# A change to a kernel

A Trainium2 kernel in raw Bass. Each change is traced through the code before it is run; then its result is given, and at the end why.

## The inputs

From the reference program:

~~~python
D_MODEL = 1024
BATCH = 1
SEQ = 256
DEPTH = 2
N_Q_HEADS = 8
N_KV_HEADS = 2
HEAD_DIM = 64
Q_GROUP = N_Q_HEADS // N_KV_HEADS
WINDOW = 128
BLOCK = 128
ROPE_THETA = 500000.0
ROT_DIM = HEAD_DIM // 4
ATTN_WIDTH = N_Q_HEADS * HEAD_DIM
KV_WIDTH = N_KV_HEADS * HEAD_DIM
NEG_INF = -1e30
CONV_WIDTH = D_MODEL // 2
CONV_K = 3
SSM_WIDTH = D_MODEL // 2
SSM_GROUP = 16
SSM_GROUPS = SSM_WIDTH // SSM_GROUP
SSM_STATE = 64
DT_MIN = 1e-3
DT_MAX = 1e-1
N_BRANCH = 3
GATE_WIDTH = N_BRANCH * D_MODEL
FFN_HIDDEN = -(-8 * D_MODEL // (3 * 256)) * 256
NORM_EPS = 1e-6
IN_SIZES = (ATTN_WIDTH, KV_WIDTH, KV_WIDTH, CONV_WIDTH, CONV_WIDTH, CONV_WIDTH, SSM_WIDTH, GATE_WIDTH)
IN_COLS = sum(IN_SIZES)
IN_SPLITS = tuple(int(v) for v in np.cumsum(IN_SIZES)[:-1])
EPS = 1e-6
CHUNK = 128
RET_HEADS = 4
RET_DK = 256
RET_DV = 512
RET_QK = RET_HEADS * RET_DK
RET_V = RET_HEADS * RET_DV
ROPE_BASE = 10000.0
SSD_INNER = 2 * D_MODEL
SSD_HEADDIM = 64
SSD_GROUPS = 4
SSD_STATE = 128
def setup_inputs(seed=0):
    out = dict(first_inputs(seed))
    for name, value in second_inputs(seed + 1).items():
        if name != "x":
            out[name + "_2"] = value
    return out
def setup_inputs(seed=0):
    import zlib
    import numpy as np
    out = dict(_drawn_inputs(seed))
    spreads = {}
    factors = {'b_gate': 5.222,
     'attn_sinks': 2.931,
     'ssm_a_re': 8.0,
     'ssm_b_re': 3.067,
     'ssm_b_im': 3.123,
     'ssm_c_re': 3.103,
     'ssm_c_im': 3.126,
     'conv_b_2': 2.879,
     'd_skip_2': 5.741,
     'ssd_norm_w_2': 3.835,
     'norm_ffn_w_2': 2.796,
     'final_norm_w_2': 2.89}
    for name, (base, spread) in spreads.items():
        noise = np.random.default_rng([zlib.crc32(name.encode()), seed]).standard_normal(out[name].shape)
        drawn = base * np.exp(spread * noise) if base else spread * noise
        out[name] = __import__('jax').numpy.asarray(drawn.astype(out[name].dtype))
    for name, factor in factors.items():
        out[name] = (out[name] * factor).astype(out[name].dtype)
    return out
~~~

## The kernel

This version passes the check below. Parts that the changes do not touch are left out, as marked.

~~~python
from contextlib import ExitStack
import concourse.bass as bass
from concourse import mybir
ALU = mybir.AluOpType
ACT = mybir.ActivationFunctionType
AX_X = mybir.AxisListType.X
F32 = mybir.dt.float32
F32R = mybir.dt.float32r
BF16 = mybir.dt.bfloat16
P = 128
T = 256
D = 1024
KD = D // P
DEPTH = 2
# ... lines 15 to 24 left out
SCORE_BANKS = 0, 1, 2
ROPE_BANKS = 2, 3, 0
N1 = 512 // P
STEP = 4
CH = T // STEP
PAIRS = 16
PC = 32
# ... lines 32 to 42 left out
SH, SP_, SG = 32, 64, 4
# ... lines 44 to 46 left out
P1 = {}
# ... lines 48 to 51 left out
    P1[_name] = (_at, _at + _n)
# ... lines 53 to 64 left out
for _name, _n in (("ones_d", P), ("ones_i", P), ("ident", P), ("g_mid", KD), ("g_final", KD),
                  ("rope_c", T), ("rope_s", T), ("rope_r", P), ("mask", TRI)):
# ... lines 67 to 83 left out
def raw_end(n):
    return V0 if n == 0 else U0
ORDER1 = (
    {
# ... lines 88 to 90 left out
        7: (("prep_d",), ("rope", 2)),
        9: (("scaled",),),
        10: (("rope_mul", 0),),
        12: (("out_table",),),
# ... lines 95 to 112 stand in the diff
        33: (("scores", 1), ("scores", 2)),
        34: (("mask", 1),),
        35: (("mask", 2), ("scores", 3), ("mask", 3), ("scores", 4)),
# ... lines 116 to 132 stand in the diff
        3: (("scaled",), ("h", 0), ("h", 1), ("h", 2), ("h", 3), ("lows",)),
# ... lines 134 to 149 stand in the diff
        25: (("rot", 3), ("scan",)),
        27: (("scores", 0), ("scores", 1)),
# ... lines 152 to 160 stand in the diff
        44: (("pv_lo", 0), ("pt", 1)),
        45: (("gelu_lo",), ("pt_copy", 1)),
        46: (("pv", 0), ("pv", 1), ("pv_copy", 0), ("pv_lo", 1)),
        47: (("pt", 2), ("pt", 3), ("pt_copy", 2), ("pt_copy", 3)),
        48: (("pv", 2), ("pv", 3), ("pv_copy", 1), ("pt", 4), ("pt", 5), ("pt_copy", 4), ("pt_copy", 5)),
        49: (("pv", 4), ("pv", 5), ("pt", 6), ("pt_copy", 6), ("pt", 7), ("pt_copy", 7), ("pv_lo", 2),
            ("pv_copy", 2)),
        50: (("pv_lo", 3), ("pv", 6), ("pv", 7), ("pv_copy", 3)),
# ... lines 169 to 220 left out
    after = {0: ("mean",), 1: ("roots",), 2: ("tok",), 3: ("h", 0), 4: ("h", 1), 5: ("h", 2), 6: ("h", 3), 7: ("lows",),
             8: ("plain",), 9: ("moved",), 10: ("dt",), 11: ("dt_copy",), 12: ("dt_rows",), 13: ("softplus",)}
# ... lines 223 to 260 left out
P_N = max(P1_N, P2_N)
C1_FIRST = C1["rope_c"][0]
def hybrid_kernel(nc, weights, x_t, p_d, c1_d, c2_d, decay_d, out_t):
    with ExitStack() as ctx:
        top = [16512]
        def place(name, shape, dtype=F32, at=None, lead=0):
            n = 4
            for v in shape[1:]:
                n *= v
            n += 4 * lead
            if at is None:
                at = top[0]
                top[0] += -(-n // 32) * 32
            assert at + n <= nc.sbuf_usable_end, (name, at + n)
            if lead:
                flat = nc.alloc_sbuf_tensor_at(name, [shape[0], n // 4], dtype, offset=at)
                return flat[:, lead:].rearrange("p (a b) -> p a b", a=shape[1])
            return nc.alloc_sbuf_tensor_at(name, shape, dtype, offset=at)
# ... lines 279 to 300 left out
        p_at = top[0]
        p1 = place("p1", [P, P_N])
        fac = place("fac", [P, 2 * STEP, PAIRS])
        arena = top[0]
        def in_arena(name, at, shape, dtype=F32, lead=0):
            return place(name, shape, dtype, arena + at, lead)
# ... lines 307 to 315 left out
        u = in_arena("u", 24576, [P, N1, STEP, CH])
# ... lines 317 to 320 left out
        tm = in_arena("tm", 55296, [P, 2, PAIRS * CH])
        xst = in_arena("xst", 63488, [P, 2, PAIRS, CH])
        cab = in_arena("cab", 71680, [P, 2, PAIRS, PC])
        turn = in_arena("turn", 75776, [P, 2, PAIRS, CH])
        decay = in_arena("decay", 83968, [P, PAIRS, CH])
        probt = in_arena("probt", 88064, [P, 2, TRI])
        vt = in_arena("vt", 88064, [P, T])
# ... lines 328 to 337 left out
        glu = in_arena("glu", 51200, [P, 2, 2 * T])
        yv = in_arena("yv", 34816, [P, N1, T])
        yv_hi = in_arena("yv_hi", 38912, [P, N1, T], F32R)
# ... lines 341 to 347 stand in the diff
        tiny = in_arena("tiny", 50240, [P, 32, PAIRS])
        sqm = in_arena("sqm", 88064, [P, KD, T])
        r1 = in_arena("r1", 96256, [P, T])
        m2 = in_arena("m2", 97280, [P, T])
        soft = place("soft", [P, 10, 2, HEADS], at=work_at + 4160)
# ... lines 353 to 387 left out
        def par1(name, a=0, b=None):
            lo, hi = P1[name]
            return p1[:, lo + a:hi if b is None else lo + b]
        def par2(name, a=0, b=None):
            lo, hi = P2[name]
# ... lines 393 to 399 left out
        def sem(name):
            return ctx.enter_context(nc.semaphore(name))
# ... lines 402 to 431 left out
        params = sem("params")
# ... lines 433 to 450 left out
        dve_step = sem("dve_step")
        dve_step2 = sem("dve_step2")
        a_prep = sem("a_prep")
        v_prep = sem("v_prep")
# ... lines 455 to 470 stand in the diff
        a_gelu = sem("a_gelu")
        v_yb = sem("v_yb")
        a_yshi = sem("a_yshi")
# ... lines 474 to 535 left out
        class Layer:
            def __init__(self, second, n):
                self.n = n
                self.slab = n * S2 + DEPTH * S1 if second else n * S1
                self.four = n * (T2 // 4) + DEPTH * (T1 // 4) if second else n * (T1 // 4)
                self.split = n + (DEPTH if second else 0)
                self.norm = 2 * self.split
                self.ffn = n * FF + (DEPTH * FF if second else 0)
        def wait_used(eng, at, i):
            eng.wait_ge(used, at.slab + (i + 1 + RING))
# ... lines 546 to 553 left out
        class Later:
            def __init__(self, at, it, slabs, tiles, ffn=0):
                self.n, self.norm, self.split, self.it = at.n, at.norm, at.split, it
                self.slab = at.slab + it * slabs
                self.four = at.four + it * (tiles // 4)
                self.ffn = at.ffn + it * ffn
        @block.sync
        def _(sp):
# ... lines 562 to 572 left out
            sp.dma_start(p1[:, 0:RATES], p_d[0, :, 0:RATES]).then_inc(vectors_in, 16)
            sp.dma_start(p1[:, RATES + 3 * PAIRS:], p_d[0, :, RATES + 3 * PAIRS:]).then_inc(params, 16)
# ... lines 575 to 592 left out
        def _(pool):
            nc.gpsimd.memset(zpad[:, :], 0.0).then_inc(pad_ok, 1)
            def square(at, b):
# ... lines 596 to 598 left out
                nc.gpsimd.tensor_tensor(sqz[:, b % 4, :], xs[:, b, :], xs[:, b, :], ALU.mult).then_inc(p_zsq, 1)
            def squares_sum(at, g):
                pool.wait_ge(p_zsq, at.n * 16 + (4 * g + 4))
                nc.gpsimd.tensor_tensor(sqz[:, 0:2, :], sqz[:, 0:2, :], sqz[:, 2:4, :], ALU.add).then_inc(p_zpair, 1)
                pool.wait_ge(p_zpair, at.n * 4 + (g + 1))
# ... lines 604 to 609 stand in the diff
                    for b in range(4 * g, 4 * g + 4):
                        square(at, b)
                    squares_sum(at, g)
        @block.tensor
        def _(pe):
# ... lines 615 to 636 left out
            def products(at, i, dst, col, width, ks, hi, lo, first=True, last=True, need=None):
# ... lines 638 to 684 left out
            def slab_k8(at, i, t, need=None, hi=h_hi, lo=h_lo):
                weights_of(at, i)
                bank(at, t)
                products(at, i, acc[t % 4][:, 0:T], 0, P, range(KD), hi, lo, need=need).then_inc(used, 1)
# ... lines 689 to 701 left out
            def slab_k4(at, i, t, hi, lo, need=None):
                weights_of(at, i)
                bank(at, t)
                part_k4(at, i, t, range(4), hi, lo, need).then_inc(used, 1)
# ... lines 706 to 720 left out
            def slabs_long(at, i, t, n, blocks, hi, lo, need=None):
                bank(at, t)
                for m in range(n):
# ... lines 724 to 727 left out
                    products(at, i + m, acc[t % 4][:, 0:T], 0, P, ks, hi, lo, m == 0, m == n - 1, need).then_inc(used, 1)
# ... lines 729 to 759 left out
                def act_ready(k):
                    pe.wait_ge(ff_lo, at.ffn + (k + 1))
                for n in range(KD):
                    slabs_long(at, so + 3 * n, to + n, 3, FF, f_hi, f_lo, act_ready if n == 0 else None)
# ... lines 764 to 770 stand in the diff
                        pe.wait_ge(a_v, at.n + 1)
                    else:
                        pe.wait_ge(v_rope, at.n * 5 + (3, 0, 4, 5)[g])
                else:
                    pe.wait_ge(a_bt, at.n * 8 + (g - 3))
                for k in range(4):
                    last = nc.tensor.transpose(mid[g % 4][:, k * P:(k + 1) * P],
                                               bs[part][:, first + k, :, :].rearrange("p i c -> p (i c)"), con1("ident"))
                last.then_inc(pe_tr, 1)
            def s5_lag(at):
                pe.wait_ge(a_bt, at.n * 8 + 5)
                if at.n == 0:
                    pe.wait_ge(v_prep, 3)
                for pair in range(PAIRS):
                    for i in range(1, STEP):
                        dst = mid[0][PC * i:PC * i + PC, pair * PC:(pair + 1) * PC]
                        mm(dst, bs[0][:, pair, i, :], cab[:, 0, pair, :], start=True, stop=False, tile_position=(0, PC * i))
                        last = mm(dst, bs[1][:, pair, i, :], cab[:, 1, pair, :], start=False, stop=True,
                                  tile_position=(0, PC * i))
                last.then_inc(pe_lag, 1)
            def s5_in(at, j):
# ... lines 792 to 797 left out
                for part in range(2):
                    for blk in range(N1):
                        cols = slice((part * N1 + blk) * CH, (part * N1 + blk + 1) * CH)
                        for c in range(4):
                            rows = slice(PC * c, PC * c + PC)
                            last = mm(mid[q][rows, cols], bt[:, part, 4 * blk + q, rows], u4[:, blk, q, 0:CH], start=True, stop=True,
                                      tile_position=(0, PC * c))
# ... lines 805 to 811 stand in the diff
                    for j in range(STEP):
                        for q in range(4):
                            pair = blk * 4 + q
                            at_col = (blk % 2) * T + j * CH
                            dst = mid[2 + blk // 2][PC * q:PC * q + PC, at_col:at_col + CH]
                            if j:
                                mm(dst, lag[:, pair, j - 1, :], u4[:, blk, q, 1:CH + 1], start=True, stop=False,
                                   tile_position=(0, PC * q))
                            re, im = (ce[part][:, pair, j - 1, :] if j else cab[:, part, pair, :] for part in range(2))
                            mm(dst, re, xst[:, 0, pair, :], start=j == 0, stop=False, tile_position=(0, PC * q))
                            last = mm(dst, im, xst[:, 1, pair, :], start=False, stop=True, tile_position=(0, PC * q))
# ... lines 823 to 833 left out
            def value_rows(at):
                wait_out(pe, at, V0)
                for r in range(2):
                    last = nc.tensor.transpose(mid[1][:, r * P:(r + 1) * P], vt[:, r * P:(r + 1) * P], con1("ident"))
                last.then_inc(pe_v, 1)
            def scores(at, h):
# ... lines 840 to 1113 left out
        def _(act):
# ... lines 1115 to 1161 left out
            def ffn(at, second):
# ... lines 1163 to 1179 left out
                if at.split + 1 < 2 * DEPTH:
                    act.dma_start(p1[:, :], p_d[at.split + 1, :, :]).then_inc(params, 16)
# ... lines 1182 to 1187 left out
                elif at.split + 1 < 2 * DEPTH:
                    act.wait_ge(params, 16 * (at.split + 2))
# ... lines 1190 to 1198 left out
                if at.split + 1 == 2 * DEPTH:
                    ln_exp()
                residual(at, second, KD - 1)
                if at.split + 1 < 2 * DEPTH:
# ... lines 1203 to 1205 left out
            def prep_c(at):
                act.wait_ge(v_prep, at.n * 3 + 1)
                nc.scalar.activation(tiny[:, 2, :], tiny[:, 1, :], ACT.Exp).then_inc(a_prep, 1)
                act.wait_ge(v_prep, at.n * 3 + 2)
                nc.scalar.activation(tiny[:, 26, :], tiny[:, 5, :], ACT.Sin).then_inc(a_prep, 1)
                nc.scalar.activation(tiny[:, 27, :], tiny[:, 6, :], ACT.Sin, bias=HALF_PI).then_inc(a_prep, 1)
            def power_zero(at):
                for part, name in enumerate(("b_re", "b_im")):
                    nc.scalar.copy(bs[part][:, :, STEP - 1, :],
                                   par1(name).rearrange("p (a c) -> p a c", a=PAIRS)).then_inc(a_power, 1)
            def spread(at, q):
# ... lines 1217 to 1220 left out
                for j in range(STEP):
                    r, k = (j - 1, 1) if j else (STEP - 1, 0)
                    last = nc.scalar.copy(u4[PC * r:PC * r + PC, :, q, k:k + CH], u[PC * q:PC * q + PC, :, j, :])
                last.then_inc(a_u4, 1)
            def turned_copy(at, g):
                part, first = g // 4, 4 * (g % 4)
# ... lines 1227 to 1233 stand in the diff
                                          mid[0][PC * row:PC * row + PC, :].rearrange("p (a c) -> p a c", a=PAIRS))
                last.then_inc(a_lag, 1)
            def softmax(at):
# ... lines 1237 to 1243 left out
            def gelu(at):
                nc.scalar.preload_act_table(ACT.Gelu_apprx_tanh)
                for blk in range(N1):
                    act.wait_ge(v_yb, at.n * N1 + (blk + 1))
                    nc.scalar.activation(ysg[:, blk, :].rearrange("p (k j) -> p k j", j=STEP),
# ... lines 1249 to 1301 left out
            act.dma_start(p1[:, RATES:RATES + 3 * PAIRS], p_d[0, :, RATES:RATES + 3 * PAIRS]).then_inc(rates_in, 16)
# ... lines 1303 to 1383 left out
            def roots(at, lo, hi):
                which = 0 if lo == 0 else 1
                ln_exp()
                act.wait_ge(v_rm, at.n * 4 + hi)
                nc.scalar.activation(rr[:, lo:hi, :], ms[:, lo:hi, :], ACT.Ln).then_inc(a_log2, 1)
                act.wait_ge(a_log2, at.n * 2 + (which + 1))
                nc.scalar.activation(rr[:, lo:hi, :], rr[:, lo:hi, :], ACT.Exp, scale=-0.5).then_inc(a_root2, 1)
# ... lines 1391 to 1504 left out
        def _(dve):
            tt, ts, stt = nc.vector.tensor_tensor, nc.vector.tensor_scalar, nc.vector.scalar_tensor_tensor
            copy = nc.vector.tensor_copy
            ADD, SUB, MUL, MAX, MIN = ALU.add, ALU.subtract, ALU.mult, ALU.max, ALU.min
            class Steps:
                def __init__(self):
                    self.n = 0
                    self.turned_back = self.scanned = None
                def next(self):
                    self.n += 1
                    return self.n
            def split(at, i):
                slot = i % RING
                dve.wait_ge(hi_done, at.slab + (i + 1))
                tt(w_lo[:, slot, :], w_raw[:, slot, :], w_hi[:, slot, :].bitcast(F32), SUB).then_inc(lo_v, 1)
            def gained(at, second, b):
# ... lines 1521 to 1523 left out
                stt(g_lo[:, b, :], x[:, b, :], gain, g_hi[:, b, :].bitcast(F32), MUL, SUB).then_inc(gain_lo, 1)
# ... lines 1525 to 1537 left out
            def scaled_first(j):
                a = slice(2 * j, 2 * j + 2)
                tt(work[:, a, :], xd[:, a, :], rinv[:, :].unsqueeze(1).to_broadcast([P, 2, T]), MUL).then_inc(hf_ok, 1)
            def low_h(at, j):
                dve.wait_ge(hhi_ok, at.split * 4 + (j + 1))
                a = slice(2 * j, 2 * j + 2)
                tt(h_lo[:, a, :], work[:, a, :], h_hi[:, a, :].bitcast(F32), SUB).then_inc(h_ok, 1)
            def raw(split_n, gain, b):
                dve.wait_ge(start_hi, split_n * KD + (b + 1))
                stt(g_lo[:, b, :], x[:, b, :], gain[:, b:b + 1], g_hi[:, b, :].bitcast(F32), MUL, SUB).then_inc(start_lo, 1)
# ... lines 1548 to 1603 left out
            def ffn(at, second, own=None):
# ... lines 1605 to 1610 left out
                def pair(now, first):
                    for b in range(2):
# ... lines 1613 to 1630 left out
                        tt(f_lo[:, k, :], f_prod[:, b:b + 1, :], f_hi[:, k, :].bitcast(F32), SUB).then_inc(ff_lo, 1)
# ... lines 1632 to 1634 left out
                if at.split + 1 < 2 * DEPTH:
                    dve.wait_ge(params, 16 * (at.split + 2))
                if at.split + 1 == DEPTH:
                    tt(gain2[:, :], p1[:, 0:KD], con1("g_mid"), MUL).then_inc(v_gain2, 1)
# ... lines 1639 to 1661 left out
            def prep(at, own):
                a_re, a_im = par1("a_re"), par1("a_im")
                dve.wait_ge(a_prep, at.n * 4 + 1)
                tt(tiny[:, 1, :], a_re, tiny[:, 0, :], MUL).then_inc(v_prep, 1)
# ... lines 1666 to 1678 left out
                stt(tiny[:, 6, :], tiny[:, 5, :], -1.0, tiny[:, 5, :], MUL, MIN).then_inc(v_prep, 1)
            def prep_c(at, own):
# ... lines 1681 to 1683 left out
                l_re, l_im = fac[:, 0, :], fac[:, 1, :]
# ... lines 1685 to 1698 left out
                tt(tiny[:, 12, :], l_re, l_im, MUL).then_inc(dve_step, 1)
                dve.wait_ge(dve_step, own.next())
            def prep_d(at, own):
                a_re, a_im = par1("a_re"), par1("a_im")
                l_re, l_im = fac[:, 0, :], fac[:, 1, :]
                l2_re, l2_im = fac[:, 2, :], fac[:, 3, :]
                nc.vector.memset(decay[:, :, 0:1], 0.0)
                copy(decay[:, :, 1:CH], tiny[:, 9, :].unsqueeze(2).to_broadcast([P, PAIRS, CH - 1]))
# ... lines 1707 to 1709 left out
                tt(l2_re, tiny[:, 10, :], tiny[:, 11, :], SUB)
                tt(l2_im, tiny[:, 12, :], tiny[:, 12, :], ADD).then_inc(dve_step, 1)
                dve.wait_ge(dve_step, own.next())
                tt(turn[:, 0, :, 0], tiny[:, 3, :], tiny[:, 4, :], SUB)
                tt(turn[:, 1, :, 0], tiny[:, 5, :], tiny[:, 5, :], ADD)
                tt(tiny[:, 6, :], l2_re, l_re, MUL)
                tt(tiny[:, 7, :], l2_im, l_im, MUL)
                tt(tiny[:, 8, :], l2_re, l_im, MUL)
                tt(tiny[:, 9, :], l2_im, l_re, MUL)
# ... lines 1719 to 1722 left out
                tt(fac[:, 4, :], tiny[:, 6, :], tiny[:, 7, :], SUB)
                tt(fac[:, 5, :], tiny[:, 8, :], tiny[:, 9, :], ADD)
                tt(fac[:, 6, :], tiny[:, 10, :], tiny[:, 11, :], SUB)
                tt(fac[:, 7, :], tiny[:, 12, :], tiny[:, 12, :], ADD)
# ... lines 1727 to 1733 stand in the diff
                tt(tiny[:, 21, :], tiny[:, 15, :], a_im, MUL).then_inc(dve_step, 1)
                dve.wait_ge(dve_step, own.next())
                tt(tiny[:, 22, :], tiny[:, 18, :], tiny[:, 19, :], ADD)
                tt(tiny[:, 23, :], tiny[:, 20, :], tiny[:, 21, :], SUB).then_inc(dve_step, 1)
# ... lines 1738 to 1741 left out
            def out_table(at, own):
                c_re = par1("c_re").rearrange("p (a c) -> p a c", a=PAIRS)
                c_im = par1("c_im").rearrange("p (a c) -> p a c", a=PAIRS)
                f_re = tiny[:, 24, :].unsqueeze(2).to_broadcast([P, PAIRS, PC])
                f_im = tiny[:, 25, :].unsqueeze(2).to_broadcast([P, PAIRS, PC])
                t0 = ptmp[:, 0, 0:PAIRS * PC].rearrange("p (a c) -> p a c", a=PAIRS)
                t1 = ptmp[:, 1, 0:PAIRS * PC].rearrange("p (a c) -> p a c", a=PAIRS)
                tt(cab[:, 0, :, :], c_re, f_re, MUL)
                tt(t0, c_im, f_im, MUL)
                tt(cab[:, 1, :, :], c_re, f_im, MUL)
                tt(t1, c_im, f_re, MUL).then_inc(dve_step, 1)
                dve.wait_ge(dve_step, own.next())
                tt(cab[:, 0, :, :], cab[:, 0, :, :], t0, SUB)
                stt(cab[:, 1, :, :], cab[:, 1, :, :], -1.0, t1, MUL, SUB).then_inc(v_prep, 1)
            def double(at, own, k):
                n = 1 << k
                if k == 0:
                    dve.wait_ge(v_prep, at.n * 3 + 3)
                old, new = turn[:, :, :, 0:n], turn[:, :, :, n:2 * n]
                cos_n, sin_n = (turn[:, part, :, n - 1:n].unsqueeze(1).to_broadcast([P, 2, PAIRS, n]) for part in range(2))
                t = ptmp[:, :, 0:PAIRS * n].rearrange("p r (a c) -> p r a c", a=PAIRS)
                tt(new, old, cos_n, MUL)
                tt(t, old, sin_n, MUL).then_inc(dve_step, 1)
                dve.wait_ge(dve_step, own.next())
# ... lines 1766 to 1799 stand in the diff
                tt(prob[:, 6, 0:T], con1("rope_s"), rinv[:, :], MUL).then_inc(dve_step, 1)
                dve.wait_ge(dve_step, own.next())
            def rope(at, own, b):
# ... lines 1803 to 1806 left out
                dve.wait_ge(dve_step, own.next())
                tt(qk[:, b, :], qk[:, b, :], prob[:, b, 0:T], ADD).then_inc(v_rope, 1)
            def rot(at, own, j):
# ... lines 1810 to 1815 stand in the diff
                t = tm[:, :, :].rearrange("p r (b q c) -> p r b q c", q=4, c=CH)[:, :, :, q, :]
                tt(z, bu, cos, MUL)
                tt(t, bu, sin, MUL).then_inc(v_rot, 1)
# ... lines 1819 to 1822 left out
                tt(flat[0], flat[0], tm[:, 1, :], ADD)
                tt(flat[1], flat[1], tm[:, 0, :], SUB).then_inc(dve_step, 1)
# ... lines 1825 to 1833 left out
            def turn_states(at, own):
                dve.wait_ge(dve_step, own.scanned)
                cos, sin = turn[:, 0, :, :], turn[:, 1, :, :]
                t0, t1 = (tm[:, part, :].rearrange("p (a c) -> p a c", a=PAIRS) for part in range(2))
# ... lines 1838 to 1842 left out
                tt(xst[:, 0, :, :], xst[:, 0, :, :], t0, SUB)
                tt(xst[:, 1, :, :], xst[:, 1, :, :], t1, ADD).then_inc(v_x, 1)
                dve.wait_ge(v_x, at.n + 1)
# ... lines 1846 to 1852 left out
            def scores(at, h):
                dve.wait_ge(pe_s, at.n * 8 + (h + 1))
                bank, mask = mid[SCORE_BANKS[h % 3]], con1("mask")
# ... lines 1856 to 1859 left out
            def maxima(at, own):
# ... lines 1861 to 1864 left out
                tt(soft[:, 4, :, :], sinks, soft[:, 1, :, :], SUB).then_inc(v_max, 1)
            def normalize(at, own):
# ... lines 1867 to 1869 left out
                nc.vector.reciprocal(soft[:, 8, :, :], soft[:, 7, :, :]).then_inc(dve_step, 1)
# ... lines 1871 to 1875 left out
            def attended(at, a):
                dve.wait_ge(a_ohi, at.n * 4 + (a + 1))
                tt(o_lo[:, a, :], mid[0][:, 0:T], o_hi[:, a, :].bitcast(F32), SUB).then_inc(v_olo, 1)
            def gelu(at):
                for blk in range(N1):
                    dve.wait_ge(a_yshi, at.n * N1 + (blk + 1))
                    tt(ys_lo[:, blk, :], ysg[:, blk, :], ys_hi[:, blk, :].bitcast(F32), SUB).then_inc(v_yslo, 1)
            def conv_lo(at, b):
                dve.wait_ge(a_chi, at.n * 4 + (b + 1))
                tt(cv_lo[:, b, :], cy[:, b % 2, :], cv_hi[:, b, :].bitcast(F32), SUB).then_inc(v_clo, 1)
            def glu_low(at, n):
                mine = slice(2 * n, 2 * n + 2)
                dve.wait_ge(a_yvhi, at.n * 2 + (n + 1))
                tt(yv_lo[:, mine, :], yv[:, mine, :], yv_hi[:, mine, :].bitcast(F32), SUB).then_inc(v_yvlo, 1)
            def mixed_low(at, n):
                mine = slice(2 * n, 2 * n + 2)
                dve.wait_ge(a_mhi, at.n * 4 + (n + 1))
                tt(h_lo[:, mine, :], work[:, mine, :], h_hi[:, mine, :].bitcast(F32), SUB).then_inc(v_mlo, 1)
            def first_slab(at, own, i):
# ... lines 1895 to 1897 left out
                if U0 <= i < raw_end(at.n):
                    wait_used(dve, at, i)
                    tt(u[:, i - U0, :, :].rearrange("p j k -> p k j"), bank[:, 0:T].rearrange("p (k j) -> p k j", j=STEP),
                       rinv[:, :].rearrange("p (k j) -> p k j", j=STEP), MUL).then_inc(out[i % 4], 1)
# ... lines 1902 to 1931 left out
                elif AO0 <= i < MX0:
                    n, g = (i - AO0, 0) if i < SO0 else (i - SO0, 16)
                    mine = slice(2 * n, 2 * n + 2)
# ... lines 1935 to 1939 left out
                    add = branch[:, n % 2, :].rearrange("p (b t) -> p b t", b=2)
# ... lines 1941 to 1943 left out
                    if g == 0:
                        wait_out(dve, at, CO0 + n)
                        tt(work[:, mine, :], work[:, mine, :], add, ADD).then_inc(dve_step, 1)
                        dve.wait_ge(dve_step, own.next())
                    else:
                        tt(work[:, mine, :], work[:, mine, :], add, ADD).then_inc(v_mg, 1)
                elif GL0 <= i < AO0:
                    n = i - GL0
                    mine = slice(2 * n, 2 * n + 2)
# ... lines 1953 to 1955 left out
                    tt(yv[:, mine, :], ysg[:, mine, :], glu[:, n, :].rearrange("p (b t) -> p b t", b=2), MUL).then_inc(v_yv, 1)
# ... lines 1957 to 1974 left out
            for j in range(4):
# ... lines 1976 to 1980 left out
                tt(g_lo[:, 2 * j:2 * j + 2, :], xd[:, 2 * j:2 * j + 2, :], g_hi[:, 2 * j:2 * j + 2, :].bitcast(F32),
                   SUB).then_inc(start_lo, 2)
# ... lines 1983 to 1988 left out
            for n in range(DEPTH):
                at = Layer(False, n)
                for task in tasks1(n):
# ... lines 1992 to 1996 left out
                    elif task[0] == "h":
                        if at.n:
                            scaled_x(at, p1[:, 0:KD], work, task[1])
# ... lines 2000 to 2007 left out
                        scaled_tables(own)
                    elif task[0] == "prep_d":
                        prep_d(at, own)
# ... lines 2011 to 2024 stand in the diff
                        rot(at, own, task[1])
                    elif task[0] == "turn":
                        turn_states(at, own)
# ... lines 2028 to 2031 left out
                    elif task[0] == "mask":
                        scores(at, task[1])
                    elif task[0] == "maxima":
                        maxima(at, own)
                    elif task[0] == "normalize":
                        normalize(at, own)
                    elif task[0] == "gelu_lo":
                        gelu(at)
                    elif task[0] == "pv_lo":
# ... lines 2041 to 2071 left out
            def dt(at, own):
                dve.wait_ge(pe_dt, at.n * 3 + 2)
                tt(dts[:, 0, :, :], mid[0][:, 0:2 * SH].rearrange("p (r h) -> p r h", r=2),
                   par2("dt_b").unsqueeze(1).to_broadcast([P, 2, SH]), ADD).then_inc(dve_step2, 1)
# ... lines 2076 to 2081 left out
                nc.vector.reciprocal(s2, s).then_inc(dve_step2, 1)
# ... lines 2083 to 2100 left out
            def dt_sums(at):
# ... lines 2102 to 2105 left out
                lo = sums[SH:2 * SH, :]
                tt(lo, mid[0][SH:2 * SH, P:P + T], lo.bitcast(F32), SUB).then_inc(v_dt, 1)
# ... lines 2108 to 2128 left out
            def roots(at, own, lo, hi):
                dve.wait_ge(a_root2, at.n * 2 + (1 if lo == 0 else 2))
# ... lines 2131 to 2163 left out
            def z_low(at, j):
                blk = Z_ORDER[j]
                dve.wait_ge(a_shi, at.n * 16 + (j + 1))
                tt(s_lo[:, blk, :], pr[:, j % 2, :], s_hi[:, blk, :].bitcast(F32), SUB).then_inc(v_slo, 1)
# ... lines 2168 to 2170 left out
            def low_r(at, b):
                dve.wait_ge(a_rhi, at.n * 16 + (b + 1))
                tt(r_lo[:, b, :], pr[:, b % 2, :], r_hi[:, b, :].bitcast(F32), SUB).then_inc(v_flo, 1)
            def second_slab(at, own, i):
# ... lines 2175 to 2201 left out
                elif SO_S + KD <= i < WO_S:
                    n, part = (i - SO_S - KD) // 2, (i - SO_S) % 2
                    if part == 1:
# ... lines 2205 to 2215 left out
                        tt(m_lo[:, n, :], work[:, n, :], m_hi[:, n, :].bitcast(F32), SUB).then_inc(v_mlo2, 1)
# ... lines 2217 to 2225 left out
            for n in range(DEPTH):
                at = Layer(True, n)
                for task in tasks2():
# ... lines 2229 to 2244 left out
                    elif task[0] == "lows":
# ... lines 2246 to 2248 left out
                        tt(wdt_lo[:, :, :], par2("w_dt").rearrange("p (k h) -> p k h", k=KD), wdt_hi[:, :, :].bitcast(F32),
                           SUB).then_inc(v_dt, 1)
# ... lines 2251 to 2290 left out
            for j in range(4):
                pair = slice(2 * j, 2 * j + 2)
                tt(work[:, pair, :], xg[:, pair, :], rinv[:, :].unsqueeze(1).to_broadcast([P, 2, T]), MUL).then_inc(hf_ok, 1)
def kernel(x, norm_mix, w_in, b_gate, attn_sinks, w_attn_o, conv_w, w_conv_o, ssm_a_re, ssm_a_im, ssm_b_re, ssm_b_im,
# ... lines 2295 to 2327 left out
    at = 0
    def push(part):
        nonlocal at
        part = part.reshape(-1, P, SLAB)
# ... lines 2332 to 2336 left out
    for n in range(DEPTH):
# ... lines 2338 to 2354 left out
        def put(name, value):
            lo, hi = P1[name]
# ... lines 2357 to 2378 left out
    for n in range(DEPTH):
# ... lines 2380 to 2385 left out
        for part in (xbc, g, z):
# ... lines 2387 to 2396 left out
        def put2(name, value):
            lo, hi = P2[name]
# ... lines 2399 to 2409 left out
    def put_c1(name, value):
        lo, hi = C1[name]
# ... lines 2412 to 2426 left out
    turn = np.zeros((P, P), f32)
# ... lines 2428 to 2457 left out
~~~

## The check

Each version is built for the chip and then run in the instruction-level simulator with its race detector on. The run must end, and the outputs must be finite and agree with the reference within bounds. A version can fail by a data race, a semaphore race, a deadlock, NaN or inf, wrong values, a read of memory that it has not written, or a refusal by the build. The simulator fills memory that was never written with NaN and refuses most reads of bytes that still belong to an earlier tile. The race detector takes semaphore waits and drains, with what follows from them, as order. Queue order serves between TensorE's matmuls and transposes, except in the row-tile case below; on another engine it does not order a compute instruction's write after an earlier compute instruction's read, whatever the distance. It also counts as data races, when nothing orders them, two engines on one PSUM bank and 32-partition quadrant, reads included; two matmuls from different row tiles of one tiling mode into one bank and quadrant; and two Pool instructions in which different Q7 cores both read or both write the same 16 partitions, the cores being counted from each operand's start partition. A wait on an engine's compute instruction covers its earlier compute instructions. Most reads of SBUF or PSUM bytes last written under another tensor's name are refused, padding included.

## Change 1, to the kernel above

~~~diff
--- before.py
+++ after.py
@@ -95,18 +95,14 @@
         14: (("power", 0),),
         15: (("rope", 3), ("rope_mul", 1)),
         17: (("rope", 4),),
-        18: (("double", 0), ("double", 1)),
         19: (("rope_mul", 2),),
-        21: (("vt",), ("vt_copy",), ("power", 1)),
+        21: (("vt",), ("vt_copy",)),
         22: (("rope_mul", 3), ("rope_mul", 4)),
         23: (("spread", 0),),
-        24: (("power", 2),),
-        26: (("power", 3), ("spread", 1), ("spread", 2), ("spread", 3)),
-        27: (("double", 2),),
-        28: (("tr", 0), ("tr", 1), ("tr", 2), ("tr", 3), ("tr", 4), ("double", 3), ("double", 4), ("tr", 5),
-            ("tr", 6), ("tr", 7), ("tr_copy", 0), ("tr_copy", 1), ("tr_copy", 2), ("tr_copy", 3), ("tr_copy", 4),
-            ("tr_copy", 5), ("tr_copy", 6), ("lag",), ("bu", 0), ("tr_copy", 7), ("lag_zero",), ("lag_copy", 0),
-            ("lag_copy", 1), ("double", 5), ("lag_copy", 2)),
+        26: (("spread", 1), ("spread", 2), ("spread", 3)),
+        28: (("tr", 0), ("tr", 1), ("tr", 2), ("tr", 3), ("tr", 4), ("tr", 5), ("tr", 6), ("tr", 7),
+            ("tr_copy", 0), ("tr_copy", 1), ("tr_copy", 2), ("tr_copy", 3), ("tr_copy", 4), ("tr_copy", 5),
+            ("tr_copy", 6), ("lag",), ("bu", 0), ("tr_copy", 7), ("lag_copy", 0), ("lag_copy", 1), ("lag_copy", 2)),
         29: (("bu", 1), ("rot", 0), ("bu", 2), ("bu", 3), ("rot", 1)),
         30: (("rot", 2), ("rot", 3)),
         31: (("scores", 0), ("mask", 0), ("scan",)),
@@ -116,17 +112,16 @@
         36: (("mask", 4), ("turn",), ("scores", 5)),
         38: (("scores", 6), ("scores", 7), ("mask", 5)),
         39: (("mask", 6), ("mask", 7)),
-        40: (("out_power", 1), ("maxima",)),
-        41: (("out_power", 2),),
-        42: (("out_power", 3), ("softmax",), ("normalize",)),
+        40: (("maxima",),),
+        42: (("softmax",), ("normalize",)),
         45: (("cx",), ("ssm_y",), ("gelu",), ("pt", 0)),
         46: (("pt", 1), ("pt_copy", 0), ("pt_copy", 1)),
         47: (("pv_lo", 0),),
         48: (("pv", 0), ("pv", 1), ("pt", 2), ("pt", 3), ("pv_copy", 0), ("pt_copy", 2)),
-        49: (("pv", 2), ("pt_copy", 3), ("gelu_lo",), ("pv_lo", 1), ("pv", 3), ("pt", 4), ("pv_copy", 1), ("pt", 5),
-            ("pt_copy", 4), ("pt_copy", 5), ("pv_lo", 2)),
-        50: (("pv", 4), ("pv", 5), ("pt", 6), ("pv_copy", 2), ("pt_copy", 6), ("pt", 7), ("pt_copy", 7), ("pv", 6),
-            ("pv", 7), ("pv_copy", 3), ("pv_lo", 3)),
+        49: (("pv", 2), ("pt_copy", 3), ("gelu_lo",), ("pv_lo", 1), ("pv", 3), ("pt", 4), ("pv_copy", 1),
+            ("pt", 5), ("pt_copy", 4), ("pt_copy", 5), ("pv_lo", 2)),
+        50: (("pv", 4), ("pv", 5), ("pt", 6), ("pv_copy", 2), ("pt_copy", 6), ("pt", 7), ("pt_copy", 7),
+            ("pv", 6), ("pv", 7), ("pv_copy", 3), ("pv_lo", 3)),
     },
     {
         1: (("mean",), ("roots",)),
@@ -134,16 +129,14 @@
         4: (("rope", 0), ("rope_mul", 0), ("rope", 1)),
         5: (("power", 0), ("rope_mul", 1)),
         7: (("rope", 2), ("rope", 3)),
-        8: (("rope_mul", 2), ("power", 1)),
+        8: (("rope_mul", 2),),
         9: (("rope_mul", 3), ("spread", 0), ("rope", 4)),
         10: (("rope_mul", 4), ("vt",), ("vt_copy",)),
-        11: (("spread", 1), ("power", 2)),
-        13: (("power", 3),),
+        11: (("spread", 1),),
         16: (("tr", 0), ("tr", 1), ("tr", 2), ("tr_copy", 0)),
         17: (("tr_copy", 1),),
         18: (("tr_copy", 2), ("tr", 3), ("tr_copy", 3), ("tr", 4), ("tr_copy", 4), ("tr", 5), ("tr_copy", 5)),
-        20: (("tr", 6), ("tr", 7), ("lag",), ("spread", 2), ("spread", 3), ("tr_copy", 6), ("tr_copy", 7),
-            ("lag_zero",)),
+        20: (("tr", 6), ("tr", 7), ("lag",), ("spread", 2), ("spread", 3), ("tr_copy", 6), ("tr_copy", 7)),
         21: (("bu", 0), ("bu", 1), ("rot", 0), ("lag_copy", 0), ("lag_copy", 1), ("lag_copy", 2)),
         22: (("bu", 2), ("rot", 1), ("bu", 3)),
         23: (("rot", 2),),
@@ -152,9 +145,9 @@
         29: (("scores", 2), ("turn",)),
         32: (("mask", 0), ("mask", 1), ("mask", 2)),
         33: (("scores", 3), ("mask", 3), ("scores", 4)),
-        34: (("out_power", 1), ("mask", 4)),
-        36: (("out_power", 2), ("scores", 5), ("scores", 6), ("mask", 5)),
-        37: (("out_power", 3), ("mask", 6), ("scores", 7), ("mask", 7), ("maxima",)),
+        34: (("mask", 4),),
+        36: (("scores", 5), ("scores", 6), ("mask", 5)),
+        37: (("mask", 6), ("scores", 7), ("mask", 7), ("maxima",)),
         40: (("cx",), ("softmax",), ("normalize",)),
         42: (("ssm_y",),),
         43: (("pt", 0), ("gelu",), ("pt_copy", 0)),
@@ -341,7 +334,8 @@
         yv_lo = in_arena("yv_lo", 43008, [P, N1, T], F32R)
         bt = in_arena("bt", 55296, [P, 2, PAIRS, P])
         bs = [in_arena("bs_re", 16384, [P, PAIRS, STEP, PC]), in_arena("bs_im", 91136, [P, PAIRS, STEP, PC])]
-        lag = in_arena("lag", 91136, [P, PAIRS, STEP, PC])
+        lag = place("lag", [P, PAIRS, STEP - 1, PC], at=p_at + 4 * P1["b_re"][0])
+        assert PAIRS * (STEP - 1) * PC <= P1["c_re"][1] - P1["b_re"][0] and P1["c_re"][0] == P1["b_re"][0] + 2 * PAIRS * PC
         ce = [in_arena("ce_re", 47104, [P, PAIRS, STEP, PC]), in_arena("ce_im", 75776, [P, PAIRS, STEP, PC])]
         u4 = place("u4", [P, N1, 4, CH + 1], at=work_at)
         ptmp = in_arena("ptmp", 46144, [P, 2, PAIRS * PC])
@@ -455,16 +449,19 @@
         pe_rope = sem("pe_rope")
         v_rope = sem("v_rope")
         pe_bu = sem("pe_bu")
-        v_power = sem("v_power")
+        p_power = sem("p_power")
+        v_fac = sem("v_fac")
+        p_step = sem("p_step")
         a_power = sem("a_power")
         a_u4 = sem("a_u4")
         pe_tr = sem("pe_tr")
         a_bt = sem("a_bt")
         pe_lag = sem("pe_lag")
-        v_lag = sem("v_lag")
+        p_lag = sem("p_lag")
         v_u4 = sem("v_u4")
         a_lag = sem("a_lag")
-        v_ce = sem("v_ce")
+        p_ce = sem("p_ce")
+        p_turn = sem("p_turn")
         v_rot = sem("v_rot")
         v_x = sem("v_x")
         pe_y = sem("pe_y")
@@ -604,6 +601,70 @@
                 if g:
                     pool.wait_ge(pe_zm, at.n * 4 + g)
                 nc.gpsimd.tensor_tensor(zq[:, :], sqz[:, 0, :], sqz[:, 1, :], ALU.add).then_inc(p_zsum, 1)
+            class Products:
+                def __init__(self):
+                    self.n = 0
+                def next(self):
+                    self.n += 1
+                    return self.n
+            mine = Products()
+            times = nc.gpsimd.tensor_tensor
+            def power(at, p):
+                i = STEP - 1 - p
+                l_re, l_im = (fac[:, 2 * (p - 1) + part, :].unsqueeze(1).unsqueeze(3).to_broadcast([P, 2, PAIRS, PC])
+                              for part in range(2))
+                lo, hi = P1["b_re"][0], P1["b_im"][1]
+                b = p1[:, lo:hi].rearrange("p (r a c) -> p r a c", r=2, a=PAIRS)
+                by_re, by_im = (tm[:, k, :].rearrange("p (r a c) -> p r a c", r=2, a=PAIRS) for k in range(2))
+                times(by_re, b, l_re, ALU.mult)
+                times(by_im, b, l_im, ALU.mult).then_inc(p_step, 1)
+                pool.wait_ge(p_step, mine.next())
+                times(bs[0][:, :, i, :], by_re[:, 0, :, :], by_im[:, 1, :, :], ALU.subtract)
+                times(bs[1][:, :, i, :], by_re[:, 1, :, :], by_im[:, 0, :, :], ALU.add).then_inc(p_power, 1)
+                pool.wait_ge(p_power, at.n * 3 + p)
+            def powers(at):
+                if at.n == 0:
+                    pool.wait_ge(params, 16)
+                pool.wait_ge(v_fac, at.n + 1)
+                wait_used(pool, at, raw_end(at.n) - 1)
+                for p in range(1, STEP):
+                    power(at, p)
+            def lag_zero(at):
+                pool.wait_ge(a_power, at.n * 2 + 2)
+                pool.wait_ge(v_prep, at.n * 3 + 3)
+                nc.gpsimd.memset(lag[:, :, :, :], 0.0).then_inc(p_lag, 1)
+            def double(at, k):
+                n = 1 << k
+                old, new = turn[:, :, :, 0:n], turn[:, :, :, n:2 * n]
+                cos_n, sin_n = (turn[:, part, :, n - 1:n].unsqueeze(1).to_broadcast([P, 2, PAIRS, n]) for part in range(2))
+                t = tm[:, 0, 0:2 * PAIRS * n].rearrange("p (r a c) -> p r a c", r=2, a=PAIRS)
+                times(new, old, cos_n, ALU.mult)
+                times(t, old, sin_n, ALU.mult).then_inc(p_step, 1)
+                pool.wait_ge(p_step, mine.next())
+                times(new[:, 0, :, :], new[:, 0, :, :], t[:, 1, :, :], ALU.subtract)
+                times(new[:, 1, :, :], new[:, 1, :, :], t[:, 0, :, :], ALU.add).then_inc(p_turn, 1)
+                pool.wait_ge(p_turn, k + 1)
+            def out_power(at, j):
+                l_re, l_im = (fac[:, 2 * (j - 1) + part, :].unsqueeze(1).unsqueeze(3).to_broadcast([P, 2, PAIRS, PC])
+                              for part in range(2))
+                by_re, by_im = (tm[:, k, :].rearrange("p (r a c) -> p r a c", r=2, a=PAIRS) for k in range(2))
+                if j == 1:
+                    pool.wait_ge(v_x, at.n + 1)
+                times(by_re, cab[:, :, :, :], l_re, ALU.mult)
+                times(by_im, cab[:, :, :, :], l_im, ALU.mult).then_inc(p_step, 1)
+                pool.wait_ge(p_step, mine.next())
+                times(ce[0][:, :, j - 1, :], by_re[:, 0, :, :], by_im[:, 1, :, :], ALU.add)
+                times(ce[1][:, :, j - 1, :], by_re[:, 1, :, :], by_im[:, 0, :, :], ALU.subtract).then_inc(p_ce, 1)
+                pool.wait_ge(p_ce, at.n * 3 + j)
+            for n in range(DEPTH):
+                at = Layer(False, n)
+                powers(at)
+                lag_zero(at)
+                if n == 0:
+                    for k in range(6):
+                        double(at, k)
+                for j in range(1, STEP):
+                    out_power(at, j)
             for n in range(DEPTH):
                 at = Layer(True, n)
                 for g in range(SG):
@@ -764,7 +825,7 @@
             def s5_turned(at, g):
                 part, first = g // 4, 4 * (g % 4)
                 if g == 0:
-                    pe.wait_ge(v_power, at.n * 3 + 3)
+                    pe.wait_ge(p_power, at.n * 3 + 3)
                     pe.wait_ge(a_power, at.n * 2 + 2)
                 if g < 4:
                     if g == 1:
@@ -805,7 +866,7 @@
                 last.then_inc(pe_bu, 1)
             def s5_out(at):
                 pe.wait_ge(v_x, at.n + 1)
-                pe.wait_ge(v_ce, at.n * 3 + 3)
+                pe.wait_ge(p_ce, at.n * 3 + 3)
                 pe.wait_ge(v_mask, at.n * 8 + 6)
                 pe.wait_ge(a_lag, at.n * 3 + 3)
                 for blk in range(N1):
@@ -1227,7 +1288,9 @@
                 act.wait_ge(pe_tr, at.n * 8 + (g + 1))
                 nc.scalar.copy(bt[:, part, first:first + 4, :].rearrange("p a s -> p (a s)"), mid[g % 4][:, :]).then_inc(a_bt, 1)
             def lag_copy(at, j):
-                act.wait_ge(v_lag, at.n + 1)
+                if j == 0:
+                    act.wait_ge(p_lag, at.n + 1)
+                    act.wait_ge(pe_lag, at.n + 1)
                 for i in range(j + 1):
                     row = STEP - 1 - (j - i)
                     last = nc.scalar.copy(lag[PC * i:PC * i + PC, :, j, :],
@@ -1727,7 +1790,7 @@
                 ts(tiny[:, 15, :], l_re, -1.0, None, ADD)
                 tt(tiny[:, 16, :], tiny[:, 13, :], tiny[:, 14, :], ADD).then_inc(dve_step, 1)
                 dve.wait_ge(dve_step, own.next())
-                nc.vector.reciprocal(tiny[:, 17, :], tiny[:, 16, :])
+                nc.vector.reciprocal(tiny[:, 17, :], tiny[:, 16, :]).then_inc(v_fac, 1)
                 tt(tiny[:, 18, :], tiny[:, 15, :], a_re, MUL)
                 tt(tiny[:, 19, :], l_im, a_im, MUL)
                 tt(tiny[:, 20, :], l_im, a_re, MUL)
@@ -1766,34 +1829,6 @@
                 tt(new[:, 0, :, :], new[:, 0, :, :], t[:, 1, :, :], SUB)
                 tt(new[:, 1, :, :], new[:, 1, :, :], t[:, 0, :, :], ADD).then_inc(dve_step, 1)
                 dve.wait_ge(dve_step, own.next())
-            def power(at, own, p):
-                i = STEP - 1 - p
-                if p == 1:
-                    wait_used(dve, at, raw_end(at.n) - 1)
-                l_re, l_im = (fac[:, 2 * (p - 1) + part, :].unsqueeze(1).unsqueeze(3).to_broadcast([P, 2, PAIRS, PC])
-                              for part in range(2))
-                lo, hi = P1["b_re"][0], P1["b_im"][1]
-                b = p1[:, lo:hi].rearrange("p (r a c) -> p r a c", r=2, a=PAIRS)
-                by_re, by_im = (tm[:, k, :].rearrange("p (r a c) -> p r a c", r=2, a=PAIRS) for k in range(2))
-                tt(by_re, b, l_re, MUL)
-                tt(by_im, b, l_im, MUL).then_inc(dve_step, 1)
-                dve.wait_ge(dve_step, own.next())
-                tt(bs[0][:, :, i, :], by_re[:, 0, :, :], by_im[:, 1, :, :], SUB)
-                tt(bs[1][:, :, i, :], by_re[:, 1, :, :], by_im[:, 0, :, :], ADD).then_inc(v_power, 1)
-                dve.wait_ge(v_power, at.n * 3 + p)
-            def lag_zero(at):
-                dve.wait_ge(pe_lag, at.n + 1)
-                nc.vector.memset(lag[:, :, 0:STEP - 1, :], 0.0).then_inc(v_lag, 1)
-            def out_power(at, own, j):
-                l_re, l_im = (fac[:, 2 * (j - 1) + part, :].unsqueeze(1).unsqueeze(3).to_broadcast([P, 2, PAIRS, PC])
-                              for part in range(2))
-                by_re, by_im = (tm[:, k, :].rearrange("p (r a c) -> p r a c", r=2, a=PAIRS) for k in range(2))
-                tt(by_re, cab[:, :, :, :], l_re, MUL)
-                tt(by_im, cab[:, :, :, :], l_im, MUL).then_inc(dve_step, 1)
-                dve.wait_ge(dve_step, own.next())
-                tt(ce[0][:, :, j - 1, :], by_re[:, 0, :, :], by_im[:, 1, :, :], ADD)
-                tt(ce[1][:, :, j - 1, :], by_re[:, 1, :, :], by_im[:, 0, :, :], SUB).then_inc(v_ce, 1)
-                dve.wait_ge(v_ce, at.n * 3 + j)
             def scaled_tables(own):
                 dve.wait_ge(tables_in, 16)
                 tt(prob[:, 5, 0:T], con1("rope_c"), rinv[:, :], MUL)
@@ -1810,6 +1845,8 @@
                 q = BU_ORDER[j]
                 dve.wait_ge(pe_bu, at.n * 4 + 4)
                 bu = mid[q][:, :].rearrange("p (r b c) -> p r b c", r=2, b=N1)
+                if at.n == 0 and j == 0:
+                    dve.wait_ge(p_turn, 6)
                 cos, sin = (turn[:, part, :, :].rearrange("p (b q) c -> p b q c", q=4)[:, :, q, :].unsqueeze(1)
                             .to_broadcast([P, 2, N1, CH]) for part in range(2))
                 z = zs[:, :, :, :].rearrange("p r (b q) c -> p r b q c", q=4)[:, :, :, q, :]
@@ -2011,14 +2048,6 @@
                     elif task[0] == "out_table":
                         dve.wait_ge(params, 16)
                         out_table(at, own)
-                    elif task[0] == "double":
-                        double(at, own, task[1])
-                    elif task[0] == "power" and task[1]:
-                        power(at, own, task[1])
-                    elif task[0] == "lag_zero":
-                        lag_zero(at)
-                    elif task[0] == "out_power":
-                        out_power(at, own, task[1])
                     elif task[0] == "rope_mul":
                         rope(at, own, task[1])
                     elif task[0] == "rot":
~~~

### Trace

1. Hunks in order.
   - ORDER1, both layers: the `double`, `power` 1-3, `lag_zero` and `out_power` tasks leave the schedule. `tr`, `lag`, `tr_copy` and `lag_copy` keep their order.
   - `lag`: moves from arena 91136, width STEP, to the bytes of `p1` starting at `b_re`, width STEP-1, with an assert.
   - Semaphores: `v_power`, `v_lag`, `v_ce` become `p_power`, `p_lag`, `p_ce`; `v_fac`, `p_step`, `p_turn` are new.
   - Pool: gains `power`, `powers`, `lag_zero`, `double`, `out_power` and a loop over both layers. Scratch for all the products is `tm`.
   - PE: `s5_turned` waits `p_power`; `s5_out` waits `p_ce`.
   - ACT: `lag_copy` 0 waits `p_lag` and `pe_lag`.
   - DVE: the reciprocal in `prep_d` increments `v_fac`; `power`, `lag_zero`, `out_power` and their dispatch lines go; `rot` waits `p_turn` 6 in layer 0.

2. Operands on Pool. All new operands (`fac`, `p1`, `tm`, `bs`, `turn`, `cab`, `ce`, `lag`) are in SBUF, so the ban on PSUM for this engine is met. Each covers partitions 0-127, so core k handles the same 16 partitions in reads and writes. Inside `power` and `double` the products are followed by `pool.wait_ge(p_step, mine.next())`. Count in layer 0: powers take 1..3, doubles 4..9, out powers 10..12; layer 1 takes 13..15 and 16..18. The increments match.

3. `fac` for Pool. Does `v_fac` cover all of `fac` 0..5? `fac` 4..7 are written before a `dve_step` wait that precedes the reciprocal, and a wait on the reciprocal covers earlier DVE instructions. `wait_ge(v_fac, at.n + 1)` closes this. `turn[:, :, :, 0]` is written earlier in `prep_d` too, so the first read in `double(at, 0)` has a written value.

4. `lag` in `p1`. Size: 16*3*32 = 1536 floats, from `b_re` over `b_im` (1024) and then `c_re` (512). Readers of those bytes: ACT `power_zero` (two `a_power` increments, waited as `at.n * 2 + 2`), Pool `power` (waited through `p_power`), and `out_table` for `c_re` (third `v_prep`, waited as `at.n * 3 + 3`). All precede the memset. ACT's partial copies then follow `p_lag`, and PE follows `a_lag` 3. The reload of `p1` in the feed-forward part has its waits in lines left out; nothing printed refutes it.

5. Removed wait: `lag_zero` used to wait `pe_lag`, because `lag` shared 91136 with `bs_im`. The new place does not share it, and ACT `lag_copy` 0 waits `pe_lag` itself before reading `mid[0]`. That closes for PSUM.

6. `power` writes `tm`, and `bt` sits on it. `tm` is 55296 to 63488. `bt` is [P, 2, 16, 128] floats, 16384 bytes, 55296 to 71680. For `power`: ACT `turned_copy` waits `pe_tr`, which follows PE's `pe.wait_ge(p_power, at.n * 3 + 3)`. The third increment sits on the last instruction of `power(at, 3)`, after its reads of `tm`. So the power products are ordered before `bt` is written.

7. `double` had scratch `ptmp` (46144 to 50240), and now has `t = tm[:, 0, 0:2 * PAIRS * n]`. Where is it relative to `bt`?
   - k = 0: n = 1, 32 floats, bytes 55296 to 55424.
   - k = 3: n = 8, 256 floats, bytes 55296 to 56320.
   - k = 5: n = 32, 1024 floats, bytes 55296 to 59392.
   - `turned_copy(at, 0)` writes `bt[:, 0, 0:4, :]`, bytes 55296 to 57344; g = 1 writes 57344 to 59392.
   Every double overlaps g = 0, and k = 5 also overlaps all of g = 1.

8. Does anything order the six doubles against `turned_copy` 0 in layer 0? On Pool the order is `powers`, then `lag_zero`, then `double` 0..5. The third `p_power` increment comes before all the doubles. PE `s5_turned` g = 0 waits `p_power` 3, `a_power` 2 and `v_rope` 3. g = 1 waits `a_v`. g = 2 and 3 wait `v_rope` 4 and 5. The `v_rope` increments come from DVE `rope`, and DVE waits on `p_turn` only at `rot` 0. ACT's `turned_copy` prints one wait, `act.wait_ge(pe_tr, at.n * 8 + (g + 1))`. None of these follows `p_turn` or a later Pool increment.

9. Could the order run the other way, with ACT before the doubles? Pool waits in `lag_zero` are `a_power` 2 and `v_prep` 3, both earlier than the transposes; inside `double` the only waits are `p_step` and `p_turn`, both Pool's own. No `a_bt` wait exists there. Could `p_lag` help? Only `lag_copy` 0 waits it, and in ORDER1 that comes after `tr_copy` 0..7. So in layer 0 the doubles and `bt` are unordered in both directions.

10. Readers of `bt` are exposed as well: `s5_in` reads `bt[:, part, ...]` on PE, with `bu` 0 issued before `rot` 0, the sole place where DVE takes `p_turn` 6. Pool's writes of `t` can land on transposed weights, and Pool's reads of `t` can meet bytes last written as `bt`. Both are consequences of the same missing order.

11. Remaining places. `out_power` uses `tm` after `v_x`, whose increment follows `turn_states`' reads of `tm`; it overwrites `turn` (75776) by `ce[1]` after the same wait, and `v_x` comes after the `rot` tasks. `s5_out` waits `p_ce` 3. In layer 1 no doubles run on Pool, so the `tm`/`bt` overlap closes there through `p_power`. No wait cycle appears: Pool waits on DVE's `v_prep`, `v_fac`, `v_x`; DVE's `rot` waits on `p_turn`, which needs only earlier items.

12. Weighing: one fault stands. The scratch of `double` moved from `ptmp` to `tm`, under `bt`, while the transposes are released by `p_power` alone. It is independent of timing for a detector based on waits. A name refusal or wrong values could follow on some schedules, but the expected first report is a data race between Pool's `tm` accesses and ACT's copy into `bt` in layer 0.

Verdict before the run: it fails with a data race (chance of passing: 5 in 100).

### Result

The version failed with a data race.

~~~text
RaceCondition: Single-core race (core 0)
WRITE(bt_101) without proper synchronization with prior op READ(tm_80) which is Pool instruction #43, but this WRITE is only synchronized with Pool instructions through #18.
Prior Instruction I-287 :  PL TensorTensor out=[dt.float32@turn_83_set+1056:[[2048, 128], [64, 16], [1, 32]]] in=[dt.float32@turn_83_set+1056:[[2048, 128], [64, 16], [1, 32]], dt.float32@tm_80_set:[[2048, 128], [1, 512]]] op=AluOpType.add  update:S[p_turn]++1
Current Instruction I-16608 : ACT TensorCopy wait:S[pe_tr]>=1 out=[dt.float32@bt_101_set:[[4096, 128], [1, 512]]] in=[dt.float32@mid0_set:[[512, 128], [1, 512]]]  update:S[a_bt]++1
~~~

## Trying a fix

Steps 7 to 9 found it: Pool #43 is the final add of `double(at, 5)`, reading `tm`. #18, 25 instructions earlier, carries the third `p_power`. `turned_copy(at, 0)` must also wait for `p_turn` 6; ACT is the first writer of `bt`, so waiting there suffices.

~~~diff
--- before.py
+++ after.py
@@ -1286,4 +1286,6 @@
             def turned_copy(at, g):
                 part, first = g // 4, 4 * (g % 4)
+                if at.n == 0 and g == 0:
+                    act.wait_ge(p_turn, 6)
                 act.wait_ge(pe_tr, at.n * 8 + (g + 1))
                 nc.scalar.copy(bt[:, part, first:first + 4, :].rearrange("p a s -> p (a s)"), mid[g % 4][:, :]).then_inc(a_bt, 1)
~~~

A wait for `p_turn` 6 covers every Pool access to the scratch, so all eight copies into `bt`, and the `s5_in` reads behind them, come later. No cycle appears: the doubles need `a_power` 2, `v_prep` 3 and Pool's own counts, all ahead of `tr_copy` 0. The remaining risk is a second fault that this one hid, in the reuse of `p1`, in `out_power` or in how layer 1 obtains `turn`, where lines are left out. Chance of passing: 77 in 100.

The patched version passed the check.

The run confirms the diagnosis in the simulator; the patched version was not run on a chip. The patch cures the fault and keeps every line of the change, but gives up overlap of the doubles with layer 0's copies into `bt`. Waiting on PE in `s5_turned` would be another place. "covers every Pool access to the scratch" holds for layer 0's powers and doubles: `out_power` uses `tm` later, behind `v_x`. In Pool's queue the doubles also stand behind the waits of `powers` on `params`, `v_fac` and `used`; `tr_copy` 0 already needs these through `p_power` 3, so they add no cycle.

## Why change 1 failed

A wait orders only what precedes the increment it counts. That rule comes from the check's text, and the Trainium skill's big-picture page calls unsynchronised engine access to one memory a real hazard. Before the change the doubles ran on DVE with scratch in `ptmp`, clear of `bt`.

On a chip. A late double could corrupt `bt` or read transposed weights as products. Whether timing there makes them meet is not run.

The trace in hindsight. The forecast before the first run was right, and by the real cause; steps 7 to 9 decided it. Step 4 left the reload of `p1` to lines left out. The patched version still has `lag` in `p1` and passes, which settles that doubt for the checker, as it does the `out_power` accesses of step 11. The exposure of the `bt` reads in step 10 goes with the same wait: `s5_lag`, ahead of `bu` 0 in PE's queue, waits `a_bt` 5, and those copies follow the wait for `p_turn` 6. The waits of `s5_in` itself stand in lines left out. Step 12 says that the transposes are released by `p_power` alone; that holds only among Pool's semaphores, since PE also waits `a_power` and `v_rope`, as step 8 lists.

To carry over. When work moves to another engine or its scratch moves to other bytes, list every tensor on the scratch's bytes. For each pair of accesses there of which one is a write, check that waits order them in one direction, directly or through other waits. The increment that releases the later access must come after the earlier access itself, not merely after a previous task that used the same scratch.
